# A change to a kernel

A Trainium2 kernel in Tile. Each change is traced through the code before it is run; then its result is given, and at the end why.

## The inputs

From the reference program:

~~~python
D_MODEL = 1024
BATCH = 1
SEQ = 512
DEPTH = 1
CTX_LEN = 256
GRID_W = 64
EPS = 1e-6
NEG_INF = -1e30
GDN_HEADS = 4
GDN_DK = 128
GDN_DV = 128
GDN_QKV = GDN_HEADS * (2 * GDN_DK + GDN_DV)
GDN_WIDTH = GDN_HEADS * GDN_DV
SHORT_CONV = 5
CHUNK = 64
ATT_HEADS = 8
ATT_KV_HEADS = 2
ATT_GROUP = ATT_HEADS // ATT_KV_HEADS
ATT_HD = 64
ATT_WIDTH = ATT_HEADS * ATT_HD
ATT_KV_WIDTH = ATT_KV_HEADS * ATT_HD
WINDOW = 128
ATT_BLOCK = 128
ROPE_BASE = 10000.0
AXIS_DIM = ATT_HD // 2
STATE_SIZES = (GDN_QKV, 2 * GDN_HEADS, 2 * GDN_HEADS, ATT_KV_WIDTH, ATT_KV_WIDTH)
REST_SIZES = (GDN_WIDTH, ATT_WIDTH, ATT_WIDTH, D_MODEL, D_MODEL)
N_STATE = GDN_QKV + 4 * GDN_HEADS + 2 * ATT_KV_WIDTH
N_IN = N_STATE + GDN_WIDTH + 2 * ATT_WIDTH + 2 * D_MODEL
DEPTH_2 = 2
PLE_DIM = 256
D_MIX = D_MODEL
MLA_HEADS = 8
MLA_NOPE = 64
MLA_ROPE = 32
MLA_V = 64
Q_LORA = 256
KV_LORA = 128
DIL_HEADS = 8
DIL_HEAD_DIM = 64
DIL_CONFIGS = ((128, 1), (512, 4), (2048, 16))
D_FF = 2816
NEG = -1e30
def setup_inputs(seed=0):
    out = dict(first_inputs(seed))
    for name, value in second_inputs(seed + 1).items():
        if name != "x":
            out[name + "_2"] = value
    return out
def setup_inputs(seed=0):
    import zlib
    import numpy as np
    out = dict(_drawn_inputs(seed))
    spreads = {}
    factors = {'ctx': 2.717,
     'norm_w': 8.0,
     'b_mod': 5.661,
     'a_log': 2.91,
     'gdn_norm_w': 26.702,
     'q_norm_w': 8.0,
     'k_norm_w': 8.0,
     'sink': 8.0,
     'q_norm_2': 58.76,
     'kv_norm_2': 29.912,
     'group_out_norm_2': 26.24,
     'norm_gains_2': 5.724}
    for name, (base, spread) in spreads.items():
        noise = np.random.default_rng([zlib.crc32(name.encode()), seed]).standard_normal(out[name].shape)
        drawn = base * np.exp(spread * noise) if base else spread * noise
        out[name] = jnp.asarray(drawn.astype(out[name].dtype))
    for name, factor in factors.items():
        out[name] = (out[name] * factor).astype(out[name].dtype)
    return out
~~~

## The kernel

This version passes the check below. Parts that the changes do not touch are left out, as marked.

~~~python
import math
from contextlib import ExitStack
import numpy as np
import concourse.bass as bass
import concourse.tile as tile
from concourse import mybir
F32 = mybir.dt.float32
F32R = mybir.dt.float32r
I32 = mybir.dt.int32
AF = mybir.ActivationFunctionType
ALU = mybir.AluOpType
AX = mybir.AxisListType
T = 512
D = 1024
EPS = 1e-6
HALVES = ((0, 256), (256, 512))
FF = 2816
NFF = FF // 128
PARTS = ((0, 8), (8, 15), (15, 22))
NEG = -1e30
class Kern:
    def __init__(self, tc, ctx, I, O):
# ... lines 23 to 31 stand in the diff
        nc = self.nc
        self.ident = self.const.tile([128, 128], F32, name="ident")
# ... lines 34 to 41 stand in the diff
        return self.psp.tile([128, 512], F32, name="ps" + kind, bufs={"n": 2, "g": 3, "x": 3}[kind])
    def wadd(self, p, n, r):
        self.wcyc = self.wcyc + [(p, n)] * n
        self.rcyc = self.rcyc + [(p, r)] * r
# ... lines 46 to 56 stand in the diff
        L = p.tile([128, 1024], F32R, name="wL", bufs=b)
        nc.scalar.activation(H[:, :n], raw[:, :n], AF.Copy)
        e = nc.vector if l == "v" else nc.gpsimd
        e.tensor_tensor(L[:, :n], raw[:, :n], H[:, :n].bitcast(F32), op=ALU.subtract)
        r = lambda t: t[:, :n].rearrange("p (k c) -> p k c", k=k)
        return r(H), r(L)
    def acc(self, ps, pairs, start=True, stop=True):
        m = len(pairs)
        for i, (l, r) in enumerate(pairs):
            self.nc.tensor.matmul(ps, lhsT=l, rhs=r, start=start and i == 0, stop=stop and i == m - 1)
    @staticmethod
    def fm(W, X, ks, kw0, c):
        out = []
        for k in ks:
            out += [(W[0][:, k - kw0, :], X[0][:, k, c[0]:c[1]]), (W[0][:, k - kw0, :], X[1][:, k, c[0]:c[1]]),
                    (W[1][:, k - kw0, :], X[0][:, k, c[0]:c[1]])]
        return out
    def split(self, H, L, src, h="a", l="v"):
        nc = self.nc
        if h == "a":
            nc.scalar.activation(H, src, AF.Copy)
        else:
            nc.vector.tensor_copy(H, src)
        e = nc.vector if l == "v" else nc.gpsimd
        e.tensor_tensor(L, src, H.bitcast(F32), op=ALU.subtract)
# ... lines 82 to 100 left out
        ps = self.ps("n")
# ... lines 102 to 107 left out
        ps = self.ps("n")
# ... lines 109 to 112 left out
    class SumSq:
        def __init__(self, K):
            self.K, self.a = K, None
        def add(self, src, scale=1.0):
            K, nc = self.K, self.K.nc
# ... lines 118 to 125 left out
        def rs(self, dim, nch, post=None, eps=EPS):
            K = self.K
            y, _ = K.rsq(K.sums([self.a], nch), nch, 1.0 / dim, eps, post)
            return K.bcast(y, nch)
    def scaled_split(self, H, L, src, gain, rsB, h="a", l="v"):
# ... lines 131 to 133 left out
        self.split(H, L, y, h, l)
    def prenorm(self, ss, c, gain):
        rsB = ss.rs(D, (c[1] - c[0]) // 128)
        for k in range(8):
            self.scaled_split(self.xnH[:, k, c[0]:c[1]], self.xnL[:, k, c[0]:c[1]], self.h[:, k, c[0]:c[1]],
                              gain[:, k:k + 1], rsB)
    def postnorm(self, ss, c, f, gain, post=None, out=None):
        nc = self.nc
        rsB = ss.rs(D, (c[1] - c[0]) // 128, post)
# ... lines 143 to 150 left out
            else:
                nc.vector.tensor_tensor(t, hk, t, op=ALU.add)
                nc.sync.dma_start(out[:, k, c[0]:c[1]], t)
        return s2
    def mods(self, p):
# ... lines 156 to 188 stand in the diff
        nc, I = self.nc, self.I
        xt = p.tile([128, 8, T], F32, name="xt")
        ct = p.tile([128, 8, 256], F32, name="ct")
        nc.sync.dma_start(xt, I["xT"])
        self.mods(p)
# ... lines 194 to 197 left out
        ps = self.ps("n")
        for i, (t, _, c) in enumerate(src):
# ... lines 200 to 205 left out
        rs, _ = self.rsq(ps[:, 0:12:2], 6, 1.0 / D, EPS)
        self.mod_cols(p, 1)
# ... lines 208 to 210 left out
        rx, rc = self.bcast(rs, 4), self.bcast(rs[:, 4:], 2)
        for t, col, r in ((xt, 0, rx), (ct, 1, rc)):
            for k in range(8):
                nc.vector.scalar_tensor_tensor(t[:, k], t[:, k], mg[:, k, col:col + 1], r, op0=ALU.mult, op1=ALU.mult)
        self.mod_cols(p, 0)
        for t, col, H, L in ((xt, 0, self.xnH, self.xnL), (ct, 1) + self.cx):
# ... lines 217 to 220 left out
    def state_tile(self, W, m=128, ctx=True):
        px = self.ps("g")
        self.acc(px[:m], self.fm(W, (self.xnH, self.xnL), range(8), 0, (0, T)))
        pc = None
        if ctx:
            pc = self.ps("n")
            self.acc(pc[:m, :256], self.fm(W, self.cx, range(8), 0, (0, 256)))
        return px, pc
    def gates(self, p):
        nc, I = self.nc, self.I
        px, pc = self.state_tile(self.w(I["wbd"], 8, 16), 16)
# ... lines 232 to 234 left out
        pt = self.ps("x")
# ... lines 236 to 241 left out
        th = t("bth")
        nc.scalar.activation(th, v[:, :, :8], AF.Tanh, scale=0.5)
        nc.vector.tensor_scalar(self.beta, th, 0.5, 0.5, op0=ALU.mult, op1=ALU.add)
# ... lines 245 to 274 left out
        pt = self.ps("x")
# ... lines 276 to 288 left out
    def conv_tile(self, p, px, pc, cw, dst):
# ... lines 290 to 298 left out
        th = p.tile([128, 772], F32, name="tA", bufs=3)[:, :n]
# ... lines 300 to 302 left out
        nc.scalar.activation(th, y, AF.Tanh, scale=0.5)
        nc.vector.scalar_tensor_tensor(dst, th, 1.0, y, op0=ALU.add, op1=ALU.mult)
# ... lines 305 to 307 left out
    def gdn_head(self, p, pe, h):
        nc, I = self.nc, self.I
# ... lines 310 to 324 left out
        px, pc = self.state_tile(self.w(I["wk"][h], 8, 128))
        self.conv_tile(pe, px, pc, cw[:, 1], kh)
        for ps, a, b in toks(kh):
            nc.scalar.activation(kT[:, a:b, :], ps[:, :128 * (b - a)].rearrange("p (c d) -> p c d", d=128), AF.Copy)
        sq = pe.tile([128, 772], F32, name="tA", bufs=3)[:, :768].rearrange("p (c d) -> p c d", d=128)
        nc.gpsimd.tensor_tensor(sq, kT, kT, op=ALU.mult)
        s6 = pe.tile([128, 6], F32, name="ks6")
        nc.vector.tensor_reduce(s6, sq, axis=AX.X, op=ALU.add)
        rs, nk = self.rsq(s6, 6, 0.25, EPS)
        rt = p.tile([128, 6], F32, name="rt", bufs=4)
        nc.vector.tensor_tensor(rt, rs, nk, op=ALU.mult)
        r2 = pe.tile([128, 6], F32, name="r2")
        nc.vector.scalar_tensor_tensor(r2, rs, 0.25, rs, op0=ALU.mult, op1=ALU.mult)
        bp = p.tile([128, 6, 2], F32, name="bp", bufs=4)
        nc.vector.tensor_tensor(bp, self.beta[:, :, h:h + 5:4], r2[:, :, None].to_broadcast([128, 6, 2]), op=ALU.mult)
        px, pc = self.state_tile(self.w(I["wv"][h], 8, 128))
        vh = pe.tile([128, 772], F32, name="tA", bufs=3)
        self.conv_tile(pe, px, pc, cw[:, 2], vh)
        for ps, a, b in toks(vh):
            for c in range(a, b):
                nc.scalar.activation(vT[:, c, :], ps[:, 128 * (c - a):128 * (c - a) + 128], AF.Copy, scale=rt[:, c:c + 1])
        px, _ = self.state_tile(self.w(I["wq"][h], 8, 128), ctx=False)
        self.conv_tile(pe, px, None, cw[:, 0], qh)
        sq = pe.tile([128, 772], F32, name="tA", bufs=3)[:, :T]
# ... lines 349 to 352 left out
    def gdn_systems(self, p, pc, pb, hp, hd):
        nc, I = self.nc, self.I
        C = pc.tile([128, 24, 128], F32, name="C", bufs=2)
        qk = p.tile([128, 2, 2, 4, 128], F32, name="qk", bufs=2)
        st = []
# ... lines 358 to 401 left out
        nc, I = self.nc, self.I
        A = p.tile([128, 1024], F32, name="big", bufs=3).rearrange("p (c d) -> p c d", d=32)
# ... lines 404 to 424 left out
    def gdn_inverse(self, p, C, dX):
# ... lines 426 to 430 left out
        for d in range(2):
            sl = slice(12 * d, 12 * d + 12)
# ... lines 433 to 438 left out
    def gdn_merge(self, p, C, Z, Y, d):
# ... lines 440 to 453 left out
        for i, (a, b) in enumerate(pairs):
# ... lines 455 to 458 left out
            if i == need:
# ... lines 460 to 462 left out
                nc.scalar.activation(Y[blk(b), 12 * d:12 * d + 12, blk(a % 2)], vy[blk(b)], AF.Copy, scale=-1.0)
        yield
        top, bot = (slice(0, 64), slice(64, 128)) if d == 0 else (slice(64, 128), slice(0, 64))
        for w in range(2):
# ... lines 467 to 471 left out
            nc.scalar.activation(Q2[bot], vq[bot], AF.Copy)
            yield
# ... lines 474 to 478 left out
            yield
    def gdn_steps(self, p, hd, st):
        nc = self.nc
        S = [None] * 8
        for step in range(6):
# ... lines 484 to 490 stand in the diff
                else:
                    c = step if d == 0 else 7 - step
                kc = H["kh"][:, self.chunk(c):self.chunk(c) + 128]
                g = 12 * d + 6 * hh + c
# ... lines 495 to 506 stand in the diff
                    nc.scalar.activation(vd, pb[:, :128], AF.Copy, scale=s["bpd"][:, c, :])
# ... lines 508 to 514 stand in the diff
                    eg = self.eg[:, c, s["r"]:s["r"] + 1]
                    if step < 4:
                        nc.scalar.activation(o, po[:, 128:256], AF.Copy)
                    else:
# ... lines 519 to 525 stand in the diff
                        nc.vector.tensor_copy(Sn, pn[:, :128])
# ... lines 527 to 532 stand in the diff
        for c in range(nch):
            nc.tensor.matmul(ps[:, 4 * c:4 * c + nh], lhsT=sq[:, 128 * c:128 * c + 128], rhs=self.hsel[:sq.shape[0], 0 if nh == 4 else 1, :nh],
                             start=True, stop=True)
        rs, _ = self.rsq(ps[:, :4 * nch].rearrange("p (c h) -> p c h", h=4)[:, :, :nh], nch * nh, 1.0 / 64, EPS)
        return rs
    def first(self, hctx):
        nc, I = self.nc, self.I
        with ExitStack() as fctx:
            self.fbp = self.pool(fctx, "fbp", 1)
            self.oacc = self.fbp.tile([128, 4, T], F32, name="oacc")
            self.eq = self.fbp.tile([128, 4, 4], F32, name="eq")
            self.rest = self.dram("rest", [24, 128, T])
# ... lines 545 to 557 stand in the diff
                        self.tables(p)
                        self.tri = self.fbp.tile([128, 2, 128], F32, name="tri")
                        nc.sync.dma_start(self.tri, I["k_tri"])
                        self.nmask = self.fbp.tile([128, 2, 128], F32, name="nmask")
                        nc.sync.dma_start(self.nmask, I["k_nmask"])
                        self.hsel = self.fbp.tile([128, 2, 4], F32, name="hsel")
# ... lines 564 to 566 left out
                    pe = self.pool(ectx, "early", 1, "right")
                    self.wadd(pe, 1, 1)
# ... lines 569 to 573 left out
                    with ExitStack() as gctx:
                        self.gates(self.pool(gctx, "gates", 1, "right"))
                    pw = self.pool(ectx, "winp", 1, "right")
                    ax = pw.tile([128, 2, T], F32, name="axt")
                    nc.sync.dma_start(ax, I["k_axial"])
                    hd = []
                    for h in range(4):
                        hd.append(self.gdn_head(gp, pe, h))
                        if h == 0:
                            self.win_kv(pw, pe, ax, KW, VW)
                        elif h < 3:
                            self.win_q(pw, ax, h - 1, QW)
                    self.wdrop(pe)
                self.late = self.pool(gdn, "late", 1)
                def rest():
                    for z in range(24):
                        W = self.w(I["wrest"][z], 8, 128, l="g")
                        ps, _ = self.state_tile(W, ctx=False)
                        t = self.late.tile([128, T], F32, name="stg", bufs=2)
                        nc.scalar.activation(t, ps, AF.Copy)
                        nc.sync.dma_start(self.rest[z], t)
                        yield
                with ExitStack() as sctx:
                    pc = self.pool(sctx, "gc", 1)
                    with ExitStack() as bctx:
                        pb = self.pool(bctx, "gbig", 1)
                        C, st, dC = zip(*[self.gdn_systems(self.late, pc, pb, hp, hd) for hp in range(2)])
                        dX = [self.gdn_blocks(pb, hp, dC[hp]) for hp in range(2)]
                    pi = self.pool(sctx, "ginv", 1)
                    Z, gens = zip(*[self.gdn_inverse(pi, C[hp], dX[hp]) for hp in range(2)])
                    for hp in range(2):
                        for s in st[hp]:
                            s["Z"] = Z[hp]
# ... lines 607 to 621 stand in the diff
        for nm in ("wkb", "wvb"):
            ps, pc = self.state_tile(self.w(I[nm], 8, 128))
            t = pe.tile([128, 772], F32, name="tA", bufs=3)[:, :768]
            nc.scalar.activation(t[:, :256], pc[:, :256], AF.Copy)
            nc.scalar.activation(t[:, 256:], ps, AF.Copy)
            raw.append(t)
        kraw, vraw = raw
        sq = pe.tile([128, 772], F32, name="tA", bufs=3)[:, :768]
        nc.scalar.activation(sq, kraw, AF.Square)
        rs = self.headnorm_rs(sq, 6, 2)
# ... lines 632 to 634 left out
        for z in range(2):
            nc.vector.tensor_copy(rx[:, :, 64 * z:64 * z + 64].rearrange("p c (h r) -> p c h r", h=2),
                                  rs.rearrange("p (c h) -> p c h", h=2)[:, :, :, None].to_broadcast([128, 6, 2, 32]))
        yk = p.tile([128, 768], F32, name="yk")
        for a, b in ((0, 4), (4, 6)):
            ps = self.ps("x")
            for c in range(a, b):
                nc.tensor.matmul(ps[:, 128 * (c - a):128 * (c - a) + 128], lhsT=rx[:, c], rhs=self.ident, start=True, stop=True)
            nc.vector.scalar_tensor_tensor(yk[:, 128 * a:128 * b], kraw[:, 128 * a:128 * b], kw, ps[:, :128 * (b - a)],
                                           op0=ALU.mult, op1=ALU.mult)
        def out(src, z, cols, n):
            H = p.tile([128, T], F32R, name="so_h", bufs=2)[:64, :n]
            L = p.tile([128, T], F32R, name="so_l", bufs=2)[:64, :n]
            self.split(H, L, src)
# ... lines 649 to 658 left out
        for c in range(6):
            ps = self.ps("x")
            nc.tensor.transpose(ps[:, :128], vraw[:, 128 * c:128 * c + 128], self.ident)
            self.v_out(p, ps[:, :128], VW[:, :, c, :], 2)
    def win_q(self, p, ax, g, QW):
        nc, I = self.nc, self.I
# ... lines 665 to 667 left out
        sq = []
        for z in range(2):
            ps, _ = self.state_tile(self.w(I["wqb"][2 * g + z], 8, 128), ctx=False)
# ... lines 671 to 673 left out
            sq.append(s)
        nc.gpsimd.tensor_tensor(sq[0], sq[0], sq[1], op=ALU.add)
        rs = self.headnorm_rs(sq[0], 4, 4).rearrange("p (c h) -> p c h", h=4)
        rx = p.tile([128, 6, 128], F32, name="rx")[:, :4]
        nc.vector.tensor_copy(rx.rearrange("p c (h r) -> p c h r", h=4), rs[:, :, :, None].to_broadcast([128, 4, 4, 32]))
        pb = self.ps("x")
        for c in range(4):
            nc.tensor.matmul(pb[:, 128 * c:128 * c + 128], lhsT=rx[:, c], rhs=self.ident, start=True, stop=True)
        for z in range(2):
            nc.vector.scalar_tensor_tensor(xs[:, z], xs[:, z], qw[:, z:z + 1], pb, op0=ALU.mult, op1=ALU.mult)
        o = self.rope_pair(p, xs[:, 0], xs[:, 1], ax[:, 0], ax[:, 1])
# ... lines 685 to 700 stand in the diff
            u = p.tile([128, T], F32, name="mu", bufs=2)
            nc.scalar.activation(u, t, AF.Tanh, scale=0.5)
# ... lines 703 to 777 stand in the diff
            self.split(yH[:, dm], yL[:, dm], t)
        ss = [self.SumSq(self) for _ in HALVES]
        ws = {}
        def tile_(dm, c):
            ps = self.ps("x" if dm % 2 else "g")
            n = c[1] - c[0]
            self.acc(ps[:, :n], self.fm(ws[dm], (yH, yL), range(8), 0, c))
            hk = self.h[:, dm, c[0]:c[1]]
            nc.vector.scalar_tensor_tensor(hk, ps[:, :n], gh[:, dm:dm + 1], hk, op0=ALU.mult, op1=ALU.add)
            for z, cc in enumerate(HALVES):
# ... lines 788 to 794 left out
        for z, c in enumerate(HALVES):
# ... lines 796 to 798 left out
        self.wdrop(p2)
    def win_scores(self, p, q, K, mk, sink, h):
        nc = self.nc
        sc = 64 ** -0.5
        den = p.tile([128, 4, 3], F32, name="wden", bufs=2)
        mn = p.tile([128, 4, 2], F32, name="wmn", bufs=2)
        rd = p.tile([128, 4], F32, name="wrd", bufs=2)
# ... lines 806 to 812 stand in the diff
            qi = q[:, 128 * i:128 * i + 128]
            self.acc(ps[:, :256], [(qi, K[:, z, :256]) for z in range(2)])
            self.acc(ps[:, 256:], [(qi, K[:, z, 256 + 128 * lo:512 + 128 * lo]) for z in range(2)])
            nc.vector.tensor_tensor_reduce(out=S[:, :512], in0=ps, in1=mk[:, 1 if i == 0 else 0], scale=-sc,
                                           scalar=sink[:, 1, h:h + 1], op0=ALU.add, op1=ALU.min, accum_out=mn[:, i, 0:1])
            m = mn[:, i, 0:1]
            n = 512
            if i in (1, 2):
                n = 640
                ps = self.ps("g")
                self.acc(ps[:, :128], [(qi, K[:, z, 384 + 128 * i:512 + 128 * i]) for z in range(2)])
                nc.vector.tensor_tensor_reduce(out=S[:, 512:], in0=ps[:, :128], in1=mk[:, 1, 384:], scale=-sc, scalar=m,
                                               op0=ALU.add, op1=ALU.min, accum_out=mn[:, i, 1:2])
                m = mn[:, i, 1:2]
            nc.scalar.activation(S[:, :n], S[:, :n], AF.Exp, bias=m, scale=-1.0, accum_out=den[:, i, 0:1])
            nc.scalar.activation(den[:, i, 1:2], sink[:, 0, h:h + 1], AF.Exp, bias=m)
            nc.vector.tensor_tensor(den[:, i, 2:3], den[:, i, 0:1], den[:, i, 1:2], op=ALU.add)
            nc.vector.reciprocal(rd[:, i:i + 1], den[:, i, 2:3])
            nc.gpsimd.tensor_tensor(S[:, :n], S[:, :n], rd[:, i:i + 1].to_broadcast([128, n]), op=ALU.mult)
        return Ss
    def win_values(self, p, Ss, V, o, odd):
        nc = self.nc
# ... lines 835 to 858 stand in the diff
        nc.scalar.activation(t[mine], pv[other], AF.Copy)
        nc.vector.tensor_tensor(o[mine], pv[mine], t[mine], op=ALU.add)
    def ffn(self, l, j, g_out, g_next):
        nc, I = self.nc, self.I
        X = (self.xnH, self.xnL)
        with ExitStack() as ctx:
            p = self.pool(ctx, "ffn", 1)
            wx = self.pool(ctx, "wx", 1)
            self.wadd(wx, 4, 0)
# ... lines 868 to 870 left out
            def gu(W, ff, c):
                if ff not in A:
                    A[ff] = tuple(p.tile([128, T], F32R, name="a" + z, bufs=9) for z in "HL")
                pg, pu = self.ps("g"), self.ps("x")
                n = c[1] - c[0]
                self.acc(pg[:, :n], self.fm(W[0], X, range(8), 0, c))
                self.acc(pu[:, :n], self.fm(W[1], X, range(8), 0, c))
# ... lines 878 to 881 left out
                self.split(A[ff][0][:, c[0]:c[1]], A[ff][1][:, c[0]:c[1]], a, h="v")
            def gw(ff):
                return [self.w(I["gu"][l, j, ff, z], 8, 128) for z in range(2)]
            ss = [self.SumSq(self) for _ in HALVES]
# ... lines 886 to 939 left out
    def split_out(self, p, src, dsts, n=128, h="a", l="v"):
        H = p.tile([128, T], F32R, name="so_h", bufs=2)[:n]
        L = p.tile([128, T], F32R, name="so_l", bufs=2)[:n]
# ... lines 943 to 948 left out
    def head_scores(self, p, passes, mask, sc):
# ... lines 950 to 953 left out
        Ss = []
        for i in range(4):
# ... lines 956 to 958 left out
            S = p.tile([128, T], F32, name="S", bufs=8)[:, :n]
# ... lines 960 to 966 left out
    def head_values(self, p, Ss, V, o, odd):
        nc = self.nc
        seg = {0: (0, 0), 1: (1, 0), 3: (1, 384), 2: (2, 0)}
        PH, PL = [], []
        for b, (js, n) in enumerate((((0,), 512), ((1, 3), 512), ((2,), 256))):
            pt = self.ps("x")
            for j in js:
                for i in range(j, 4):
                    c0 = seg[j][1] + 128 * (i - j)
                    nc.tensor.transpose(pt[:, c0:c0 + 128], Ss[i][:, 128 * j:128 * j + 128], self.ident)
            H = p.tile([128, T], F32R, name="ptH", bufs=3)[:, :n]
            L = p.tile([128, T], F32R, name="ptL", bufs=3)[:, :n]
# ... lines 979 to 981 left out
        pv = self.ps("x")
# ... lines 983 to 994 left out
    def v_out(self, p, ps, dst, nh=8):
# ... lines 996 to 1001 left out
    def mixer(self, l, G):
        nc, I = self.nc, self.I
        X = (self.xnH, self.xnL)
# ... lines 1005 to 1007 left out
        with ExitStack() as ctx:
            p = self.pool(ctx, "mix", 1)
            mk = p.tile([128, 2, T], F32, name="mk")
# ... lines 1011 to 1022 left out
            def dil():
                for g in range(2):
                    hs = slice(4 * g, 4 * g + 4)
                    for z in range(2):
                        x = []
                        for y in range(2):
                            W = self.w(I["win"][l, 3 + 4 * g + 2 * z + y], 8, 128)
# ... lines 1030 to 1043 left out
                    W = [self.w(I["wvd"][l, g, z], 4, 256) for z in range(2)]
# ... lines 1045 to 1055 left out
            fill = dil()
            self.fk = "x"
            with ExitStack() as c2:
                p2 = self.pool(c2, "mix2", 1)
# ... lines 1060 to 1067 left out
                for c in HALVES:
                    n = c[1] - c[0]
                    sq, sk = self.SumSq(self), self.SumSq(self)
# ... lines 1071 to 1095 left out
                W = self.w(I["wqr"][l], 4, 128)
# ... lines 1097 to 1129 left out
            pa = self.pool(ctx, "att", 1)
            def scores(n):
                h = n % 8
                Kd, Qd, Vd = (KM, QM, VM) if n < 8 else (KD, QD, VD)
                q = pa.tile([128, 2, T], F32R, name="qh", bufs=2)
                k = pa.tile([128, 2, T], F32R, name="kh", bufs=2)
                v = pa.tile([128, 4, 128], F32R, name="vh", bufs=2)
                r = 96 if n < 8 else 128
                if n < 8:
                    nc.sync.dma_start(q[:r].bitcast(F32), Qd[h])
                else:
                    nc.sync.dma_start(q[:r, 0, :].bitcast(F32), Qd[h])
                nc.sync.dma_start(k[:r].bitcast(F32), Kd[h])
                nc.sync.dma_start(v.bitcast(F32), Vd[h])
                q, k = q[:r], k[:r]
                if n < 8:
                    ps = [(q[:, 0], k[:, 0]), (q[:, 0], k[:, 1]), (q[:, 1], k[:, 0])]
                else:
                    ps = [(q[:, 0], k[:, 0]), (q[:, 0], k[:, 1])]
                return self.head_scores(pa, ps, mk[:, n // 8], 96 ** -0.5 if n < 8 else 64 ** -0.5), v
            self.fk = "n"
            cur = scores(0)
            f = None
            ss = [self.SumSq(self) for _ in HALVES]
            for n in range(16):
# ... lines 1155 to 1160 left out
                nxt = scores(n + 1) if n < 15 else None
# ... lines 1162 to 1164 left out
                cur = nxt
# ... lines 1166 to 1190 left out
    def ple(self, l, G, g_next):
        nc, I = self.nc, self.I
        X = (self.xnH, self.xnL)
# ... lines 1194 to 1207 left out
                t = p.tile([128, T], F32, name="pt", bufs=2)[:, :n]
# ... lines 1209 to 1230 left out
    def tables(self, p):
        nc, I = self.nc, self.I
        self.trig = self.dram("trig", [112, T])
        t = lambda nm, dt=F32: p.tile([112, T], dt, name=nm)
        pi, pf, u, kf = t("pi", I32), t("pf"), t("tu"), t("tk")
# ... lines 1236 to 1243 left out
        c1, c2 = 6.28125, 0.0019340515136718750
# ... lines 1245 to 1254 left out
    def ple_products(self, p, l, tag):
        nc, I = self.nc, self.I
        x = p.tile([128, 2, T], F32, name="px")
        nc.sync.dma_start(x, I["pT"][l])
        H = p.tile([128, 2, T], F32R, name="pxH")
        L = p.tile([128, 2, T], F32R, name="pxL")
        self.split(H, L, x)
        for z in range(2):
            W = self.w(I["wple"][l, z], 8, 128)
            for y in range(4):
                ps = self.ps(tag)
                self.acc(ps, self.fm([w_[:, 2 * y:2 * y + 2] for w_ in W], (H, L), range(2), 0, (0, T)))
                t = p.tile([128, T], F32, name="plt", bufs=2)
                nc.vector.tensor_copy(t, ps)
                nc.sync.dma_start(self.ple_dram[l, 4 * z + y], t)
            yield
    def second(self):
        nc, I = self.nc, self.I
# ... lines 1273 to 1279 left out
    def run(self, ctx, parts="fs"):
        nc, I = self.nc, self.I
# ... lines 1282 to 1284 left out
        hctx = ctx.enter_context(ExitStack())
        with ExitStack() as c1:
            self.np_, self.nb = self.pool(c1, "np1", 1), 2
            if "f" in parts:
                self.first(hctx)
        self.np_, self.nb = self.pool(ctx, "np2", 1), 3
        wp2 = self.pool(ctx, "wp2", 1)
        self.wadd(wp2, 2, 1)
        if "f" not in parts:
            with ExitStack() as c1:
                p = self.pool(c1, "alone", 1)
# ... lines 1296 to 1312 stand in the diff
    r, c = a.shape
    return a.reshape(r // n, n, c).transpose(1, 0, 2)
def _wt(w, cols=None, per=128):
    if cols is not None:
        w = w[:, cols]
    K, N = w.shape
    return w.reshape(K // 128, 128, N // per, per).transpose(2, 1, 0, 3).reshape(N // per, 128, K // 128 * per)
def _vec(v):
    return v.reshape(-1, 128).T
def _half_cols(base, heads, hd):
    h = hd // 2
    a = [base + hd * x + i for x in heads for i in range(h)]
    return a, [i + h for i in a]
def prep_second(inp):
    f = lambda k: np.asarray(inp[k])
    A = {}
    A["gains"] = f("norm_gains_2").reshape(2, 8, 8, 128).transpose(3, 0, 1, 2)
    win = f("w_in_2")
    out, kr, vd = [], [], []
    b = 416
    for l in range(2):
        tiles = [_wt(win[l], np.arange(384))]
        for g in range(2):
            for z in range(2):
                c1, c2 = _half_cols(b + 512 * z, range(4 * g, 4 * g + 4), 64)
                tiles += [_wt(win[l], c1), _wt(win[l], c2)]
        out.append(np.concatenate(tiles))
# ... lines 1340 to 1381 left out
def prep_first(inp):
    f = lambda k: np.asarray(inp[k])
    A = {}
# ... lines 1385 to 1387 left out
    A["wmod"] = f("w_mod")[0].reshape(8, 128, 3 * D)
# ... lines 1389 to 1407 left out
    qn, kn = f("q_norm_w")[0], f("k_norm_w")[0]
    A["qnw"] = np.stack([np.tile(qn[q1], 4), np.tile(qn[q2], 4)], -1)
    A["knw"] = np.concatenate([np.tile(kn[q1], 2), np.tile(kn[q2], 2)]).reshape(128, 1)
    A["sink"] = np.broadcast_to(f("sink")[0].reshape(1, 8), (128, 8))
    wa, wb = _wt(f("w_proj_a")[0]), _wt(f("w_proj_b")[0])
# ... lines 1413 to 1419 stand in the diff
    hs = np.zeros((128, 2, 4), np.float32)
    hs[ar(128), 0, ar(128) // 32] = 1
    hs[ar(128), 1, ar(128) // 32 % 2] = 1
    A["k_hsel"] = hs
    inv = np.float32(10000.0) ** (-ar(0, 32, 2, dtype=np.float32) / np.float32(32))
    t = ar(T)
    ang = np.concatenate([(t // 64).astype(np.float32)[None] * inv[:, None], (t % 64).astype(np.float32)[None] * inv[:, None]])
    ang = np.tile(ang, (4, 1)).astype(np.float64)
    A["k_axial"] = np.stack([np.cos(ang), np.sin(ang)], 1).astype(np.float32)
    p, u = ar(128)[:, None], ar(128)[None, :]
    z = np.zeros((128, 128))
    prev, nxt = np.where(u >= p, 0.0, NEG), np.where(u <= p, 0.0, NEG)
    A["k_wmask"] = np.stack([np.concatenate([z, z, prev, z], 1), np.concatenate([z, z, z, nxt], 1)], 1).astype(np.float32)
    return A
def _half_axial(base, heads):
    a = [base + 64 * x + i for x in heads for i in list(range(16)) + list(range(32, 48))]
    return a, [i + 16 for i in a]
_SHAPE = (1, T, D)
def kernel(**inputs):
# ... lines 1439 to 1442 left out
    arrays = {"in_" + k: np.ascontiguousarray(v) for k, v in arrays.items()}
    I = {k[3:]: nc.dram_tensor(k, a.shape, mybir.dt.from_np(a.dtype), kind="ExternalInput").ap() for k, a in arrays.items()}
# ... lines 1445 to 1451 left out
~~~

## The check

Each version is built for the chip and then run in the instruction-level simulator with its race detector on. The run must end, and the outputs must be finite and agree with the reference within bounds. A version can fail by a data race, a semaphore race, a deadlock, NaN or inf, wrong values, a read of memory that it has not written, or a refusal by the build. The simulator fills memory that was never written with NaN and refuses most reads of bytes that still belong to an earlier tile. Tile gives a tile its slot at its first write; tiles of one tag take their slots in the order in which the code first writes them, while other ready work may be reordered; a deadlock over slots is found when the kernel is built.

## Change 1, to the kernel above

~~~diff
--- before.py
+++ after.py
@@ -23,9 +23,8 @@
         self.tc, self.nc, self.I, self.O = tc, tc.nc, I, O
         self.n = 0
         self.const = self.pool(ctx, "const", 1)
-        self.xnp = self.pool(ctx, "xnp", 1)
         self.wp = self.pool(ctx, "wp", 1)
-        self.wcyc, self.rcyc, self.wn = [], [], 0
+        self.wcyc, self.rcyc, self.wn, self.rn = [], [], 0, 0
         self.wadd(self.wp, 2, 2)
         self.psp = ctx.enter_context(tc.tile_pool(name="psp", bufs=1, space=bass.MemoryType.PSUM))
         self.drp = ctx.enter_context(tc.tile_pool(name="drp", bufs=1, space=bass.MemoryType.DRAM))
@@ -34,8 +33,9 @@
         nc.sync.dma_start(self.ident, I["k_ident"])
         self.ones2 = self.const.tile([128, 2], F32, name="ones2")
         nc.vector.memset(self.ones2, 1.0)
-        self.xnH = self.xnp.tile([128, 8, T], F32R, name="xnH")
-        self.xnL = self.xnp.tile([128, 8, T], F32R, name="xnL")
+    def xn(self, p):
+        self.xnH = p.tile([128, 8, T], F32R, name="xnH")
+        self.xnL = p.tile([128, 8, T], F32R, name="xnL")
     def pool(self, ctx, name, bufs, side="left"):
         return ctx.enter_context(self.tc.tile_pool(name=name, bufs=bufs, side=side, reuse_waits="tile"))
     def ps(self, kind="g"):
@@ -46,11 +46,15 @@
     def wdrop(self, p):
         self.wcyc = [x for x in self.wcyc if x[0] is not p]
         self.rcyc = [x for x in self.rcyc if x[0] is not p]
+    def raw(self, ap, n):
+        p, b = self.rcyc[self.rn % len(self.rcyc)]
+        self.rn += 1
+        raw = p.tile([128, 1024], F32, name="wraw", bufs=b)
+        self.nc.sync.dma_start(raw[:, :n], ap)
+        return raw
     def w(self, ap, k, c, l="v"):
         nc, n = self.nc, k * c
-        p, b = self.rcyc[self.wn % len(self.rcyc)]
-        raw = p.tile([128, 1024], F32, name="wraw", bufs=b)
-        nc.sync.dma_start(raw[:, :n], ap)
+        raw = self.raw(ap, n)
         p, b = self.wcyc[self.wn % len(self.wcyc)]
         self.wn += 1
         H = p.tile([128, 1024], F32R, name="wH", bufs=b)
@@ -156,33 +160,27 @@
         nc, I = self.nc, self.I
         cc = p.tile([128, 8, 2], F32, name="cc")
         nc.sync.dma_start(cc, I["cc"])
-        self.sel4 = self.fbp.tile([4, 2], F32, name="sel4")
-        nc.sync.dma_start(self.sel4, I["k_sel4"])
         self.bmod = self.fbp.tile([128, 24], F32, name="bmod")
         nc.sync.dma_start(self.bmod, I["bmod"])
         th = p.tile([128, 8, 2], F32, name="cth")
         nc.scalar.activation(th, cc, AF.Tanh, scale=0.5)
         nc.vector.scalar_tensor_tensor(th, th, 1.0, cc, op0=ALU.add, op1=ALU.mult)
-        sl = p.tile([128, 8, 2], F32, name="csl")
-        nc.vector.tensor_scalar(sl, th, 0.5, None, op0=ALU.mult)
-        self.c4 = self.fbp.tile([128, 8, 4], F32R, name="c4")
-        self.split(self.c4[:, :, 0:2], self.c4[:, :, 2:4], sl)
+        self.c2 = self.fbp.tile([128, 8, 2], F32, name="c2")
+        nc.vector.tensor_scalar(self.c2, th, 0.5, None, op0=ALU.mult)
         self.mod = self.fbp.tile([128, 24, 2], F32, name="mod")
     def mod_cols(self, p, z, tag="x"):
         nc, I = self.nc, self.I
         ps = [self.ps(tag) for _ in range(2)]
         for k in range(8):
-            W = self.w(I["wmod"][k][:, 1024 * z:1024 * z + 1024], 1, 1024)
+            W = self.raw(I["wmod"][k][:, 1024 * z:1024 * z + 1024], 1024)
             for y in range(2):
-                for i in range(2):
-                    nc.tensor.matmul(ps[y][:4], lhsT=self.c4[:, k, :], rhs=W[i][:, 0, 512 * y:512 * y + 512],
-                                     start=k == 0 and i == 0, stop=k == 7 and i == 1)
-        rows = p.tile([4, 1024], F32, name="mrows", bufs=1)
+                nc.tensor.matmul(ps[y][:2], lhsT=self.c2[:, k, :], rhs=W[:, 512 * y:512 * y + 512], start=k == 0, stop=k == 7)
+        rows = p.tile([2, 1024], F32, name="mrows", bufs=1)
         for y in range(2):
-            nc.scalar.activation(rows[:, 512 * y:512 * y + 512], ps[y][:4], AF.Copy)
+            nc.scalar.activation(rows[:, 512 * y:512 * y + 512], ps[y][:2], AF.Copy)
         pc = self.ps("n")
         for t in range(8):
-            nc.tensor.matmul(pc[:, 2 * t:2 * t + 2], lhsT=rows[:, 128 * t:128 * t + 128], rhs=self.sel4, start=True, stop=True)
+            nc.tensor.matmul(pc[:, 2 * t:2 * t + 2], lhsT=rows[:, 128 * t:128 * t + 128], rhs=self.ident[:2, :2], start=True, stop=True)
         nc.vector.tensor_tensor(self.mod[:, 8 * z:8 * z + 8, :], pc[:, :16].rearrange("p (t c) -> p t c", c=2),
                                 self.bmod[:, 8 * z:8 * z + 8, None].to_broadcast([128, 8, 2]), op=ALU.add)
     def inputs(self, p):
@@ -484,7 +482,6 @@
             for z, s in enumerate(st):
                 qk, Z = s["qk"], s["Z"]
                 h, d, hh = s["h"], s["d"], s["hh"]
-                tag = "n" if z in (2, 5, 7) else "x"
                 H = hd[h]
                 if step < 2:
                     c = step if d == 0 else 1 - step
@@ -495,12 +492,12 @@
                 if S[z] is None:
                     r = H["vT"][:, c, :]
                 else:
-                    pa = self.ps(tag)
+                    pa = self.ps("x")
                     nc.tensor.matmul(pa[:, :128], lhsT=kc, rhs=S[z], start=True, stop=True)
                     r = p.tile([128, 128], F32, name="gr_", bufs=5)
                     nc.vector.scalar_tensor_tensor(r, pa[:, :128], self.negeg[:, c, s["r"]:s["r"] + 1], H["vT"][:, c, :],
                                                    op0=ALU.mult, op1=ALU.add)
-                pb = self.ps(tag)
+                pb = self.ps("x")
                 nc.tensor.matmul(pb[:, :128], lhsT=Z[:, g, :], rhs=r, start=True, stop=True)
                 if step < 5:
                     vd = p.tile([128, 128], F32, name="vd", bufs=5)
@@ -508,7 +505,7 @@
                 if c >= 2:
                     u = p.tile([128, 128], F32, name="u", bufs=5)
                     nc.vector.tensor_scalar(u, pb[:, :128], H["bp"][:, c, d:d + 1], None, op0=ALU.mult)
-                    po = self.ps(tag)
+                    po = self.ps("x")
                     nc.tensor.matmul(po[:, :128], lhsT=H["qh"][:, 128 * (c - 2):128 * (c - 1)], rhs=S[z], start=True, stop=True)
                     nc.tensor.matmul(po[:, 128:256], lhsT=qk[:, d, hh, c - 2, :], rhs=u, start=True, stop=True)
                     o = self.oacc[:, h, 128 * (c - 2):128 * (c - 1)]
@@ -519,7 +516,7 @@
                         nc.vector.tensor_tensor(o, o, po[:, 128:256], op=ALU.add)
                     nc.vector.scalar_tensor_tensor(o, po[:, :128], eg, o, op0=ALU.mult, op1=ALU.add)
                 if step < 5:
-                    pn = self.ps(tag)
+                    pn = self.ps("x")
                     nc.tensor.matmul(pn[:, :128], lhsT=H["kT"][:, c, :], rhs=vd, start=True, stop=True)
                     Sn = p.tile([128, 128], F32, name="S%d" % z, bufs=2)
                     if S[z] is None:
@@ -527,6 +524,7 @@
                     else:
                         nc.vector.scalar_tensor_tensor(Sn, S[z], s["egl"][:, c, :], pn[:, :128], op0=ALU.mult, op1=ALU.add)
                     S[z] = Sn
+            yield
     def headnorm_rs(self, sq, nch, nh):
         nc = self.nc
         ps = self.ps("x")
@@ -545,13 +543,15 @@
             QW = self.dram("QW", [8, 128, T])
             KW = self.dram("KW", [2, 128, 2, 768])
             VW = self.dram("VW", [2, 128, 6, 128])
+            xctx = fctx.enter_context(ExitStack())
+            self.xn(self.pool(xctx, "xn1", 1, "right"))
             with ExitStack() as gdn:
                 with ExitStack() as ectx:
                     pe = self.pool(ectx, "ctxn", 1, "right")
                     self.cx = tuple(pe.tile([128, 8, 256], F32R, name="c" + z) for z in "HL")
                     with ExitStack() as sctx:
                         p = self.pool(sctx, "start", 1)
-                        self.wadd(p, 2, 4)
+                        self.wadd(p, 1, 4)
                         for _ in self.ple_products(p, 0, "g"):
                             pass
                         self.inputs(p)
@@ -607,15 +607,17 @@
                         for _ in range(6):
                             for g in gens[hp]:
                                 next(g, None)
+                for _ in rest():
+                    pass
+                xctx.close()
+                wctx = fctx.enter_context(ExitStack())
+                pa = self.pool(wctx, "wina", 1, "right")
+                heads = self.win_heads(pa, QW, KW, VW)
                 with ExitStack() as sctx:
-                    self.gdn_steps(self.pool(sctx, "gst", 1), hd, st[0] + st[1])
-                    for _ in rest():
-                        pass
-            hp = self.pool(hctx, "hp", 1, "right")
-            self.h = hp.tile([128, 8, T], F32, name="h")
-            nc.sync.dma_start(self.h, I["xT"])
+                    for _ in self.gdn_steps(self.pool(sctx, "gst", 1), hd, st[0] + st[1]):
+                        next(heads)
             with ExitStack() as actx:
-                self.window(actx, QW, KW, VW)
+                self.merge_(actx, wctx, hctx, heads)
     def win_kv(self, p, pe, ax, KW, VW):
         nc, I = self.nc, self.I
         raw = []
@@ -685,16 +687,42 @@
         hs = slice(4 * g, 4 * g + 4)
         for z in range(2):
             self.split_out(p, o[z], [(QW[hs, 32 * z:32 * z + 32, :], QW[hs, 64 + 32 * z:96 + 32 * z, :])])
-    def window(self, ctx, QW, KW, VW):
-        nc, I = self.nc, self.I
-        p = self.pool(ctx, "win", 1)
-        ob = p.tile([128, 4, T], F32, name="ob")
+    def win_heads(self, p, QW, KW, VW):
+        nc, I = self.nc, self.I
+        mk = p.tile([128, 2, T], F32, name="wmk")
+        nc.sync.dma_start(mk, I["k_wmask"])
+        sink = p.tile([128, 2, 8], F32, name="sink")
+        nc.sync.dma_start(sink[:, 0], I["sink"])
+        nc.vector.tensor_scalar(sink[:, 1], sink[:, 0], -1.0, None, op0=ALU.mult)
+        kv = {}
+        def scores(h):
+            if h % 4 == 0:
+                K = p.tile([128, 2, 768], F32R, name="wK", bufs=1)
+                nc.sync.dma_start(K.bitcast(F32), KW[h // 4])
+                V = p.tile([128, 6, 128], F32R, name="wV", bufs=2)
+                nc.sync.dma_start(V.bitcast(F32), VW[h // 4])
+                kv["K"], kv[h // 4] = K, V
+            q = p.tile([128, T], F32R, name="wQ", bufs=2)
+            nc.sync.dma_start(q.bitcast(F32), QW[h])
+            return self.win_scores(p, q, kv["K"], mk, sink, h)
+        self.ob = {}
+        cur = scores(0)
+        for h in range(8):
+            if h % 2 == 0:
+                self.ob[h // 2] = p.tile([128, T], F32, name="ob%d" % (h // 2))
+            nxt = scores(h + 1) if h < 7 else None
+            self.win_values(p, cur, kv[h // 4], self.ob[h // 2], h % 2)
+            cur = nxt
+            yield
+    def merge_(self, ctx, wctx, hctx, heads):
+        nc, I = self.nc, self.I
+        p = self.pool(ctx, "merge", 1)
         ra = p.tile([128, 8, T], F32, name="ra")
+        yb = [p.tile([128, 4, T], F32R, name="yb" + z) for z in "HL"]
         gw = p.tile([128, 1], F32, name="gw")
         nc.sync.dma_start(gw, I["gdnw"])
         nc.vector.tensor_scalar(gw, gw, 0.5, None, op0=ALU.mult)
         gh = p.tile([128, 8], F32, name="gh")
-        X = (self.xnH, self.xnL)
         def silu2(z):
             t = p.tile([128, T], F32, name="mz", bufs=2)
             nc.sync.dma_start(t, self.rest[z])
@@ -703,75 +731,66 @@
             nc.vector.scalar_tensor_tensor(u, u, 1.0, t, op0=ALU.add, op1=ALU.mult)
             return u
         def gated(dm, z, ps, dst):
-            t = p.tile([128, T], F32, name="mg_", bufs=3)
+            t = p.tile([128, T], F32, name="mg_", bufs=2)
             nc.sync.dma_start(t, self.rest[8 + 8 * z + dm])
             nc.scalar.activation(t, t, AF.Tanh, scale=0.5)
             nc.vector.scalar_tensor_tensor(dst, t, 1.0, ps, op0=ALU.add, op1=ALU.mult)
-        def fill():
+        def fill(pf, ya):
             for dm in range(8):
                 W = self.w(I["wab"][dm][:, :512], 4, 128)
-                ps = self.ps("n")
-                self.acc(ps, self.fm(W, X, range(4), 0, (0, T)))
+                ps = self.ps("x")
+                self.acc(ps, self.fm(W, ya, range(4), 0, (0, T)))
                 gated(dm, 0, ps, ra[:, dm])
                 yield
-            self.mod_cols(p, 2, "n")
+            for _ in self.ple_products(pf, 1, "x"):
+                yield
+            self.mod_cols(pf, 2)
             nc.vector.tensor_scalar(gh, self.mod[:, 16:24, 0], 0.5, None, op0=ALU.mult)
             yield
-        with ExitStack() as wctx:
-            pw = self.pool(wctx, "wina", 1)
-            mk = pw.tile([128, 2, T], F32, name="wmk")
-            nc.sync.dma_start(mk, I["k_wmask"])
-            sink = pw.tile([128, 2, 8], F32, name="sink")
-            nc.sync.dma_start(sink[:, 0], I["sink"])
-            nc.vector.tensor_scalar(sink[:, 1], sink[:, 0], -1.0, None, op0=ALU.mult)
-            rs = []
+        with ExitStack() as yctx:
+            pf = self.pool(yctx, "mfill", 1)
+            ya = [pf.tile([128, 4, T], F32R, name="ya" + z) for z in "HL"]
             for h in range(4):
                 o = self.oacc[:, h].rearrange("p (c d) -> p c d", d=128)
-                sq = pw.tile([128, 4, 128], F32, name="osq", bufs=2)
+                sq = pf.tile([128, 4, 128], F32, name="osq", bufs=2)
                 nc.gpsimd.tensor_tensor(sq, o, o, op=ALU.mult)
-                v = pw.tile([128, 4], F32, name="ov", bufs=4)
+                v = pf.tile([128, 4], F32, name="ov", bufs=4)
                 nc.vector.tensor_reduce(v, sq, axis=AX.X, op=ALU.add)
                 nc.vector.scalar_tensor_tensor(v, v, 1.0 / 128, self.eq[:, h, :], op0=ALU.mult, op1=ALU.add)
                 rs, _ = self.rsq(v, 4, 1.0, 0.0)
                 nc.gpsimd.tensor_tensor(sq, o, rs[:, :, None].to_broadcast([128, 4, 128]), op=ALU.mult)
-                ps = self.ps("n")
+                ps = self.ps("x")
                 for c in range(4):
                     nc.tensor.transpose(ps[:, 128 * c:128 * c + 128], sq[:, c], self.ident)
                 u = silu2(h)
                 nc.vector.scalar_tensor_tensor(u, ps, gw, u, op0=ALU.mult, op1=ALU.mult)
-                self.split(self.xnH[:, h], self.xnL[:, h], u)
-            fg = fill()
-            kv = {}
-            def scores(h):
-                if h % 4 == 0:
-                    K = pw.tile([128, 2, 768], F32R, name="wK", bufs=1)
-                    nc.sync.dma_start(K.bitcast(F32), KW[h // 4])
-                    V = pw.tile([128, 6, 128], F32R, name="wV", bufs=2)
-                    nc.sync.dma_start(V.bitcast(F32), VW[h // 4])
-                    kv["K"], kv[h // 4] = K, V
-                q = pw.tile([128, T], F32R, name="wQ", bufs=2)
-                nc.sync.dma_start(q.bitcast(F32), QW[h])
-                return self.win_scores(pw, q, kv["K"], mk, sink, h)
-            cur = scores(0)
-            for h in range(8):
-                next(fg, None)
-                nxt = scores(h + 1) if h < 7 else None
-                self.win_values(pw, cur, kv[h // 4], ob[:, h // 2], h % 2)
-                cur = nxt
-                if h % 2:
-                    u = silu2(4 + h // 2)
-                    nc.vector.scalar_tensor_tensor(u, ob[:, h // 2], 0.5, u, op0=ALU.mult, op1=ALU.mult)
-                    self.split(self.xnH[:, 4 + h // 2], self.xnL[:, 4 + h // 2], u)
+                self.split(ya[0][:, h], ya[1][:, h], u)
+            fg = fill(pf, ya)
+            def half(h):
+                u = silu2(4 + h)
+                nc.vector.scalar_tensor_tensor(u, self.ob[h], 0.5, u, op0=ALU.mult, op1=ALU.mult)
+                self.split(yb[0][:, h], yb[1][:, h], u)
+            for h in range(3):
+                half(h)
+            for _ in heads:
+                for _ in range(4):
+                    next(fg, None)
+            half(3)
             for _ in fg:
                 pass
-        p2 = self.pool(ctx, "merge", 1)
+        wctx.close()
+        hp = self.pool(hctx, "hp", 1, "right")
+        self.h = hp.tile([128, 8, T], F32, name="h")
+        nc.sync.dma_start(self.h, I["xT"])
+        self.xn(hp)
+        p2 = self.pool(ctx, "merge2", 1)
         self.wadd(p2, 3, 1)
         yH = p2.tile([128, 8, T], F32R, name="yH")
         yL = p2.tile([128, 8, T], F32R, name="yL")
         for dm in range(8):
             W = self.w(I["wab"][dm][:, 512:], 4, 128)
             ps = self.ps("x" if dm % 2 else "g")
-            self.acc(ps, self.fm(W, X, range(4, 8), 4, (0, T)))
+            self.acc(ps, self.fm(W, yb, range(4), 0, (0, T)))
             t = p2.tile([128, T], F32, name="mt", bufs=2)
             gated(dm, 1, ps, t)
             nc.gpsimd.tensor_tensor(t, t, ra[:, dm], op=ALU.add)
@@ -806,7 +825,7 @@
         nc.gpsimd.memset(den, 0.0)
         Ss = []
         for i in range(4):
-            S = p.tile([128, 640], F32, name="wS", bufs=8)
+            S = p.tile([128, 640], F32, name="wS", bufs=6)
             Ss.append(S)
             lo = max(i - 1, 0)
             ps = self.ps("g")
@@ -835,24 +854,23 @@
         seg = {0: (0, 0, 0, 4), 1: (1, 0, 0, 4), 2: (2, 0, 0, 2), 5: (2, 256, 2, 2), 3: (3, 0, 0, 3), 4: (4, 0, 1, 3)}
         used = (512, 512, 512, 384, 384)
         col = lambda i, j: 128 * j if j < 2 else 128 * (j - max(i - 1, 0))
-        pts = []
+        pv = self.ps("g")
         for b in range(5):
-            pt = self.ps("x")
-            for j, (bb, c0, i0, ni) in seg.items():
-                if bb == b:
-                    for i in range(i0, i0 + ni):
-                        nc.tensor.transpose(pt[:, c0 + 128 * (i - i0):c0 + 128 * (i - i0) + 128],
-                                            Ss[i][:, col(i, j):col(i, j) + 128], self.ident)
-            H = p.tile([128, T], F32R, name="wPH", bufs=5)[:, :used[b]]
-            L = p.tile([128, T], F32R, name="wPL", bufs=5)[:, :used[b]]
+            js = [j for j in seg if seg[j][0] == b]
+            pt = self.ps("n")
+            for j in js:
+                _, c0, i0, ni = seg[j]
+                for i in range(i0, i0 + ni):
+                    nc.tensor.transpose(pt[:, c0 + 128 * (i - i0):c0 + 128 * (i - i0) + 128],
+                                        Ss[i][:, col(i, j):col(i, j) + 128], self.ident)
+            H = p.tile([128, T], F32R, name="wPH", bufs=3)[:, :used[b]]
+            L = p.tile([128, T], F32R, name="wPL", bufs=3)[:, :used[b]]
             self.split(H, L, pt[:, :used[b]])
-            pts.append((H, L))
-        pv = self.ps("x")
-        for x, j in enumerate((0, 1, 2, 5, 3, 4)):
-            b, c0, i0, ni = seg[j]
-            for y in range(2):
-                nc.tensor.matmul(pv[:, 128 * i0:128 * (i0 + ni)], lhsT=V[:, j, :], rhs=pts[b][y][:, c0:c0 + 128 * ni],
-                                 start=x == 0 and y == 0, stop=x == 5 and y == 1)
+            for j in js:
+                _, c0, i0, ni = seg[j]
+                for y, R in enumerate((H, L)):
+                    nc.tensor.matmul(pv[:, 128 * i0:128 * (i0 + ni)], lhsT=V[:, j, :], rhs=R[:, c0:c0 + 128 * ni],
+                                     start=j == 0 and y == 0, stop=b == 4 and y == 1)
         lo, hi = slice(0, 64), slice(64, 128)
         mine, other = (hi, lo) if odd else (lo, hi)
         t = p.tile([128, T], F32, name="wpvt", bufs=1)
@@ -1296,17 +1314,17 @@
                 self.tables(p)
                 for _ in self.ple_products(p, 0, "g"):
                     pass
+                for _ in self.ple_products(p, 1, "g"):
+                    pass
             hp = self.pool(hctx, "hp", 1, "right")
             self.h = hp.tile([128, 8, T], F32, name="h")
             nc.sync.dma_start(self.h, I["xt"])
+            self.xn(hp)
             for c in HALVES:
                 ss = self.SumSq(self)
                 for k in range(8):
                     ss.add(self.h[:, k, c[0]:c[1]])
                 self.prenorm(ss, c, self.gains[:, 0, 0])
-        with ExitStack() as c1:
-            for _ in self.ple_products(self.pool(c1, "plep", 1), 1, "g"):
-                pass
         if "s" in parts:
             self.second()
 def _ft(a, n=128):
@@ -1413,7 +1431,6 @@
     A["wab"] = np.concatenate([wa, wb], -1)
     A["wo1"] = _wt(f("w_out")[0])
     ar = np.arange
-    A["k_sel4"] = np.tile(np.eye(2, dtype=np.float32), (2, 1))
     j, i = ar(128)[:, None], ar(128)[None, :]
     A["k_tri"] = np.stack([j <= i, j >= i], 1).astype(np.float32)
     A["k_nmask"] = np.stack([np.where(j <= i, 0.0, NEG), np.where(j >= i, 0.0, NEG)], 1).astype(np.float32)
~~~

### Trace

1. The hunks, in order:
- `__init__`, `xn`: the pool `xnp` goes; `xnH`/`xnL` (16 KiB each) come from the pool handed to `xn`.
- `raw`/`w`: the raw ring gets its own counter `rn`.
- `mods`/`mod_cols`: `c4`, `sel4` and the hi/lo weights go; `c2` [128,8,2] F32 multiplies raw F32 weights, and `ident[:2, :2]` replaces `sel4`.
- `gdn_steps`: all PSUM tiles on tag "x", one `yield` per step.
- `first`: `xn1` on the right, `wadd(p, 1, 4)`, `rest()` before the steps, `wina` on the right with `heads` interleaved, then `merge_`.
- `win_heads`, `merge_`: `window` is cut in two; `yb`, `ya`, `ob0..3`, `hp`, `merge2`.
- `win_scores`: `wS` 8 to 6. `win_values`: `pv` on "g", `pt` on "n", `wPH`/`wPL` 5 to 3.
- `run`: `ple_products(.., 1, ..)` moves. `prep_first`: `k_sel4` goes.

2. `xn`: who defines `xnH` before each read? In `first`, `self.xn(self.pool(xctx, "xn1", 1, "right"))` precedes `inputs`, `gates`, the heads and `rest()`. `for _ in rest(): pass` is the last printed `state_tile` user before `xctx.close()`. The later right pools `ctxn`, `early`, `gates`, `winp` sit in `ectx` or `gctx`, which are closed by then, so `xn1` is on top of the right side. `merge_` reads `ya`, `yb`, `yH`, not `xnH`, and calls `self.xn(hp)` after `wctx.close()`. The other path calls `self.xn(hp)` before `prenorm`. No dead tile is read.

3. `mod_cols`: shapes. `lhsT=self.c2[:, k, :]` is [128,2], `rhs=W[:, 512 * y:...]` is [128,512] F32, output `ps[y][:2]`: 512 fp32, one bank, as the Trainium skill's PSUM page requires. k=0 has `start`, k=7 `stop`, one group per bank. `rows` is [2,1024]; `rows[:, 128t:128t+128]` against `ident[:2, :2]` gives [128,2], a transpose by product. The old sum of hi and lo rows equals this to fp32 precision. `ident` is loaded in `__init__`. `c2` is written as 0.5·(tanh+1)·cc before use. The raw tile goes straight from DMA to TensorE and is fully written, n=1024. Closed for the printed lines; other users of `sel4` or `c4` would be in lines left out.

4. `rn`: `w` and `raw` share the counter, the index is taken modulo the current length, and raws are freed by their splits or matmuls. In `fill` the list holds `wp` with two slots as far as printed, and each k needs one at a time. Closed.

5. `gdn_steps` on "x" with 3 slots: can the order of tiles lock? For one z the order is `pa`, `pb`, `po`, `pn`. `pa` is freed once `r` is made, which `pb` needs; `pb` by `vd` and `u`; `po` by the writes of `o`; `pn` by `Sn`. Each consumer depends only on earlier tiles, so the oldest tile can always retire. The heads between steps use "g" and "n", not "x". The two `start=True` matmuls in `po` use disjoint columns and neither is added to later. No cycle.

6. Trip counts. Six yields give six `next(heads)`: after the sixth, heads 0 to 5 are finished and `scores(6)` is issued. `ob[0]`, `ob[1]`, `ob[2]` are then complete, which `for h in range(3): half(h)` needs. `for _ in heads` runs h=6 and h=7, then ends; `ob[3]` is ready for `half(3)`. Each of those two trips advances `fg` by 4, so eight dm are done; the last loop runs two ple yields and the modulation. `ra` is filled for dm 0..7 and `gh` is written before `tile_`.

7. `wS` with 6 slots is the sharp spot. `nxt = scores(h + 1)` comes before `win_values` of `cur`. Scores(0) takes four slots, scores(1) writes S0 and S1 into the last two; S2 must wait for `Ss[0]` of head 0, whose readers are later in the code. Meanwhile `ps` "g" of scores(1) can be filled: i=2 first, i=2 second (640 case), i=3. Those three occupy all of "g", and each is drained only by a `tensor_tensor_reduce` into S2 or S3. `pv` is the fourth "g" tile and must wait too. Does head 0's `Ss[0]` get released without `pv`?

8. Following that state: `pt` b=0 and b=1 take the two "n" slots; `split` moves them into `wPH`/`wPL` slots 1 and 2. b=2 takes "n" again and splits into slot 3. b=3 needs a fourth `wPH`, blocked behind `pv`, but its transposes need only an "n" slot, which is free. `Ss[0]` is read for j=0, 1, 2 and 3 (i0=0 in each); j=5 starts at i=2 and j=4 at i=1. So after b=3's transposes `Ss[0]` is free. S2 of scores(1) then gets a slot, both i=2 `ps` tiles drain, and `pv` gets a "g" bank. b=4's `pt` has the other "n" slot, so `Ss[1]` is released too, and S3 follows. `pv` then consumes H0, H1, H2 and frees slots for b=3 and b=4. No cycle, though with no block to spare.

9. A middle trip: scores(2) wants slots of head 0's `Ss[2]` and `Ss[3]`, free after b=4, and then head 1's `Ss[0]`; the same pattern. At values(h) the three `wPH` slots of values(h-1) drain through `pv(h-1)`, which comes before the "g" tiles of scores(h+1) in tag order. At h=3, `wK` with one slot is rewritten for scores(4) after the matmuls of scores(3), whose S2 and S3 get slots freed by values(2). At h=7 there is no `nxt`. Closed.

10. `win_values` sums. Order j=0, 1, 2, 5, 3, 4; `start` only on j=0, y=0, covering all 512 columns; `stop` on b=4, y=1, one j. The transposes between go to "n" banks, and the zero region of `start` is one bank, so `pv` keeps its bits. The `used` widths match the columns transposed: 512, 512, 512, 384, 384. Correct.

11. Order through DRAM: `QW`, `KW`, `VW` are written in `ectx`, `rest` before the steps; the reads come later through Tile tiles. `ple_dram[1]` is written in `fill` before `second`. Tags "x" and "n" in `merge_`: `mod_cols` holds two "x" and then takes one "n"; earlier holders drain.

12. Space. `wina` is about 57 KiB beside the GDN tiles, replacing `xn`'s 32 KiB in a phase that lacks `gc`, `gbig` and `ginv`. At `merge2`, `yb` adds 16 KiB, while `ob` 8, `mrows` 4 and one `mg_` 2 leave: about 2 KiB net growth. The totals need lines left out.

13. `yb` with `range(4), 0` picks the same weights as `range(4, 8), 4` did. `wctx.close()` follows the last read of `ob`, so `hp` takes a free right side.

14. Weighing: the riskiest access is the first write of S2 in scores(h+1), closed by seg `3: (3, 0, 0, 3)`, whose transposes free `Ss[0]` without `pv`. What stays open is space. No printed line fails; the version is expected to pass.

Verdict before the run: it passes the check (chance of passing: 77 in 100).

### Result

The version passed the check.

## Why change 1 passed

A near version deadlocked:

~~~text
DeadlockException: Deadlock detected!
Tile wK_4766 (needed by I-4767, InstDMACopy from kernel.py::701) is waiting for a slot of tag 'wK' (without tag= or offset=, a tile's tag is its name) of pool 'wina' (bufs=1); all of that tag's slots are held by wK_3935.
Tile wPH_4095 (needed by I-4097, InstActivation from kernel.py::81) is waiting for a slot of tag 'wPH' (without tag= or offset=, a tile's tag is its name) of pool 'wina' (bufs=3); all of that tag's slots are held by wPH_4069, wPH_4078, wPH_4087.
[cut]
~~~

From that version to this one:

~~~diff
--- before.py
+++ after.py
@@ -855,22 +855,21 @@
         used = (512, 512, 512, 384, 384)
         col = lambda i, j: 128 * j if j < 2 else 128 * (j - max(i - 1, 0))
-        pts = []
+        pv = self.ps("g")
         for b in range(5):
+            js = [j for j in seg if seg[j][0] == b]
             pt = self.ps("n")
-            for j, (bb, c0, i0, ni) in seg.items():
-                if bb == b:
-                    for i in range(i0, i0 + ni):
-                        nc.tensor.transpose(pt[:, c0 + 128 * (i - i0):c0 + 128 * (i - i0) + 128],
-                                            Ss[i][:, col(i, j):col(i, j) + 128], self.ident)
+            for j in js:
+                _, c0, i0, ni = seg[j]
+                for i in range(i0, i0 + ni):
+                    nc.tensor.transpose(pt[:, c0 + 128 * (i - i0):c0 + 128 * (i - i0) + 128],
+                                        Ss[i][:, col(i, j):col(i, j) + 128], self.ident)
             H = p.tile([128, T], F32R, name="wPH", bufs=3)[:, :used[b]]
             L = p.tile([128, T], F32R, name="wPL", bufs=3)[:, :used[b]]
             self.split(H, L, pt[:, :used[b]])
-            pts.append((H, L))
-        pv = self.ps("n")
-        for x, j in enumerate((0, 1, 2, 5, 3, 4)):
-            b, c0, i0, ni = seg[j]
-            for y in range(2):
-                nc.tensor.matmul(pv[:, 128 * i0:128 * (i0 + ni)], lhsT=V[:, j, :], rhs=pts[b][y][:, c0:c0 + 128 * ni],
-                                 start=x == 0 and y == 0, stop=x == 5 and y == 1)
+            for j in js:
+                _, c0, i0, ni = seg[j]
+                for y, R in enumerate((H, L)):
+                    nc.tensor.matmul(pv[:, 128 * i0:128 * (i0 + ni)], lhsT=V[:, j, :], rhs=R[:, c0:c0 + 128 * ni],
+                                     start=j == 0 and y == 0, stop=b == 4 and y == 1)
         lo, hi = slice(0, 64), slice(64, 128)
         mine, other = (hi, lo) if odd else (lo, hi)
~~~

The easiest place to break is `win_values`, where five blocks pass through `wPH` and `wPL` rings of three slots. The version holds because `pv = self.ps("g")` takes the accumulator off the transposes' tag, and each block's matmuls follow its `split`, reading H and L at once. The first `pv` bank still queues behind the "g" tiles of `scores(h + 1)`, but `Ss[0]` is last read by `3: (3, 0, 0, 3)`, and those transposes need only an "n" slot. So S2 gets its slot, the "g" tiles drain and `pv` follows.

The near version put all five pairs in `pts` before any matmul, with `pv = self.ps("n")` as the sixth "n" tile of the call. `wPH_4095` is the fourth block's tile, waiting on `wPH_4069`, `wPH_4078` and `wPH_4087`. Those are freed only by `pv` matmuls. The two "n" slots are then likely held by the fourth and fifth `pt`, which wait for splits that need `wPH`; the message is cut there. `wK_4766` waiting on `wK_3935` is likely downstream. The rule, that tiles of one tag are first written in code order, is the check's; the cycle comes from code and message. Moving `pv` alone was not run.

On a chip. No chip run of this version is shown, and a pass in the simulator leaves that open.

The trace in hindsight. The forecast was right, and steps 7 and 8 decided it by following `pv` behind the "g" tiles to the transposes that free `Ss[0]`. One false phrase, step 8: "though with no block to spare". Three `wPH` slots plus two "n" slots let five blocks be transposed before `pv`, while freeing `Ss[0]` needs four (b=0 to b=3); one block is spare. The 57 KiB for `wina` in step 12 recounts correctly (58368 bytes without the small tiles). Step 12 rested on left-out lines for the totals, and steps 2, 3 and 4 on printed lines only; the pass settles the space doubt and the doubt about other users of `sel4` or `c4` in this kernel.

To carry over. When a change shrinks a ring below the number of tiles a loop keeps, check that each tile's last reader does not depend on the tile that waits for its slot, and that it does not need an accumulator that queues on the same PSUM tag behind tiles waiting for that ring.
